# A change to a kernel

A Trainium2 kernel in raw Bass. Each change is traced through the code before it is run; then its result is given, and at the end why.

## The inputs

From the reference program:

~~~python
D_MODEL = 1024
BATCH = 1
SEQ = 512
DEPTH = 2
N_MIXERS = 2
S5_GROUP = 16
S5_GROUPS = D_MODEL // S5_GROUP
S5_STATE = 64
N_HEADS = 16
HEAD_DIM = D_MODEL // N_HEADS
IDX_HEADS = 8
IDX_DIM = 64
TOPK_MAX = 256
Q_BLOCK = 128
ROPE_THETA = 10000.0
D_FF = ((8 * D_MODEL // 3 + 255) // 256) * 256
N_S5 = (DEPTH + 1) // 2
N_DSA = DEPTH // 2
DSA_PROJ = 3 * D_MODEL + IDX_HEADS * IDX_DIM + IDX_DIM + IDX_HEADS
EPS = 1e-6
DEPTH_2 = 1
HEAD_DIM_2 = 64
MEM_LEN = 256
NORM_EPS = 1e-6
NEG = -1e30
SCALE = HEAD_DIM_2 ** -0.5
A_HEADS = 4
A_CONFIGS = ((128, 1), (512, 4), (2048, 16))
B_HEADS = 4
SB_BLOCK = 128
C_HEADS = 4
C_KV_HEADS = 2
C_WINDOW = 128
D_HEADS = 4
MOBA_BLOCK = 256
MOBA_TOPK = 3
MOBA_QCHUNK = 16
BAND_BLOCK = 128
REL_BUCKETS = 32
REL_MAX_DIST = 2048
A_BIAS_LO = 0
C_BIAS_LO = A_HEADS
D_BIAS_LO = A_HEADS + C_HEADS
REL_HEADS = A_HEADS + C_HEADS + D_HEADS
X_HEADS = 4
X_HEAD_DIM = 64
X_W = X_HEADS * X_HEAD_DIM
X_SCALE = X_HEAD_DIM ** -0.5
def setup_inputs(seed=0):
    out = dict(first_inputs(seed))
    for name, value in second_inputs(seed + 1).items():
        if name != "x":
            out[name + "_2"] = value
    return out
def setup_inputs(seed=0):
    import zlib
    import numpy as np
    out = dict(_drawn_inputs(seed))
    spreads = {}
    factors = {'s5_lambda_re': 8.0,
     'dsa_q_norm': 8.0,
     'dsa_k_norm': 8.0,
     'g_mix_2': 3.471,
     'g_group_2': 4.552,
     'sinks_2': 8.0,
     'g_cross_2': 8.0,
     'g_mem_2': 8.0,
     'g_mlp_2': 4.118,
     'g_final_2': 2.745}
    for name, (base, spread) in spreads.items():
        noise = np.random.default_rng([zlib.crc32(name.encode()), seed]).standard_normal(out[name].shape)
        drawn = base * np.exp(spread * noise) if base else spread * noise
        out[name] = jnp.asarray(drawn.astype(out[name].dtype))
    for name, factor in factors.items():
        out[name] = (out[name] * factor).astype(out[name].dtype)
    return out
~~~

## The kernel

This version passes the check below. Parts that the changes do not touch are left out, as marked.

~~~python
from contextlib import ExitStack
import numpy as np
import concourse.bass as bass
from concourse import mybir
F32 = mybir.dt.float32
F32R = mybir.dt.float32r
I32 = mybir.dt.int32
ALU = mybir.AluOpType
ACT = mybir.ActivationFunctionType
AX = mybir.AxisListType
P = 128
S = 512
# ... lines 13 to 15 left out
EPS = 1e-6
NEG = -1e30
G, GH, GP = 64, 16, 64
CH = P // GH
# ... lines 20 to 26 stand in the diff
TOPK = min(256, S // 4)
ROUNDS = TOPK // 8
DSA_W = 3 * D + NI * HD + HD + NI
FF = 2816
FT = FF // P
# ... lines 32 to 35 left out
NREL = 12
BUCKETS = 32
BIAS_W = S + P - 1
SLOT = 2048
GAINS = ["norm_mix0", "norm_mix1", "norm_ffn0", "norm_ffn1", "g_mix", "g_cross", "g_mem", "g_mlp", "g_group"]
def shape_constants():
    f = np.float32
    row, col = np.arange(P)[:, None], np.arange(P)[None, :]
    masks = np.stack([np.where(col <= row, 0, NEG), col >= row, col < row], 1).astype(f)
# ... lines 45 to 47 left out
    rope = np.stack([np.concatenate([cos, cos], 1), np.concatenate([-sin, sin], 1)])
    rope = np.ascontiguousarray(rope.reshape(2, TB, P, HD).transpose(2, 0, 1, 3))
# ... lines 50 to 54 left out
    basis = np.zeros((BUCKETS + 3, BIAS_W), f)
    basis[bucket, np.arange(BIAS_W)] = 1
    basis[BUCKETS] = np.where(times > 0, np.log(np.maximum(times, 1)), NEG)
    basis[BUCKETS + 1] = np.where((dist >= 0) & (dist < 128), 0, NEG)
    basis[BUCKETS + 2] = np.where(dist >= 0, 0, NEG)
# ... lines 60 to 67 stand in the diff
FFN_SLOT = [8, 61]
FFN_DOWN = [4, 4, 4, 4, 4, 2]
DSA_SLOT = 42
WO_SLOT = 57
# ... lines 72 to 76 left out
MLP_SLOT = [115, 131]
SLOTS = 147
FFN_TILE, HIN_TILE, MEM_TILE, XQ_TILE, MLP_TILE = [0, 22], 44, 52, 53, [54, 62]
GLU_PANEL, FFN_PANEL, DSA_PANEL, WO_PANEL, HIN_PANEL = 0, [4, 16], 6, 14, 18
MEM_PANEL, HOUT_PANEL, XO_PANEL, MLP_PANEL = 20, 21, 23, [25, 27]
FFN_HID, MLP_HID = [0, 22], [44, 52]
def program(nc, w, out):
    with ExitStack() as ctx:
        def sem(name):
            return ctx.enter_context(nc.semaphore(name))
# ... lines 87 to 92 left out
        w_hi = fixed("w_hi", [P, 2, SLOT], F32R)
        w_lo = fixed("w_lo", [P, 2, SLOT], F32R)
        arena = fixed("arena", [P, 2 * FT * S])
        spare = fixed("spare", [P, 3072])
        ident = fixed("ident", [P, P])
        masks = fixed("masks", [P, 3, P])
        sign = fixed("sign", [P, 1])
# ... lines 100 to 114 left out
        rope = fixed("rope", [P, 2, TB, HD])
        rope_q = fixed("rope_q", [P, 2, TB, HD])
        rope_k = fixed("rope_k", [P, 2, TB, HD])
# ... lines 118 to 124 left out
        PS = ctx.enter_context(nc.psum_tensor("PS", [P, 8, 512], F32))
        KB = 1024
# ... lines 127 to 129 left out
        def place(name, where, at, shape, dt=F32):
            return nc.alloc_sbuf_tensor_at(name, shape, dt, offset=region_at[where] + at)
# ... lines 132 to 134 left out
        tab_c = place("tab_c", "arena", 32 * KB, [P, G, NC])
        tab_s = place("tab_s", "arena", 48 * KB, [P, G, NC])
        b_n = place("b_n", "arena", 64 * KB, [P, G, GH])
        b_s = place("b_s", "arena", 68 * KB, [P, G, GH])
# ... lines 139 to 145 stand in the diff
        pw_is = place("pw_is", "spare", 6912, [P, G, CH + 1])
        uT = place("uT", "x_hi", 0, [P, G, NC])
        nat_b = place("nat_b", "x_lo", 0, [G, 3, GP, GH])
        nat_c = place("nat_c", "x_hi", 0, [P, NB, 3, GP])
# ... lines 150 to 170 stand in the diff
        glu_v = place("glu_v", "spare", 2 * KB, [P, 2, 256])
# ... lines 172 to 177 stand in the diff
        tmp_a = place("tmp_a", "x_res", 4 * KB, [P, GB, CH + 1, GH])
        diag = place("diag", "rope_q", 0, [P, TB, P])
        x_out = place("x_out", "x_lo", 0, [P, TB, D])
        hT_hi = place("hT_hi", "arena", 0, [P, FT, S], F32R)
# ... lines 182 to 213 left out
        basis = place("basis", "spare", 0, [BUCKETS + 3, BIAS_W])
        table = place("table", "spare", 3 * KB, [BUCKETS + 3, NREL])
# ... lines 216 to 226 left out
        w_raw = [sem("w_raw0"), sem("w_raw1")]
        w_rounded, w_split, w_used = sem("w_rounded"), sem("w_split"), sem("w_used")
        t_free, t_first = sem("t_free"), sem("t_first")
        n_free, n_ready = sem("n_free"), sem("n_ready")
        hid_act, hid_hi, hid_done = sem("hid_act"), sem("hid_hi"), sem("hid_done")
        row_sq, row_rstd, row_mean, row_norm = sem("row_sq"), sem("row_rstd"), sem("row_mean"), sem("row_norm")
        turned, x_hi_done, x_lo_done = sem("turned"), sem("x_hi_done"), sem("x_lo_done")
        glu_sig, glu_done = sem("glu_sig"), sem("glu_done")
# ... lines 235 to 250 stand in the diff
            sem("head_sq_done"), sem("head_sum"), sem("head_rstd"), sem("head_norm"), sem("head_sin"), sem("head_cos"), sem("head_done"))
        head_t, head_t_sb = sem("head_t"), sem("head_t_sb")
        ki_squared = sem("ki_squared")
        ki_sq, ki_rs, ki_done, ki_t, ki_t_sb = sem("ki_sq"), sem("ki_rs"), sem("ki_done"), sem("ki_t"), sem("ki_t_sb")
        idx_dot, idx_relu, idx_sum, idx_chosen = sem("idx_dot"), sem("idx_relu"), sem("idx_sum"), sem("idx_chosen")
        q_padded, at_dot, at_logit, at_max, at_prob, at_turn, at_turn_sb, at_pv, at_inv, at_out = (
            sem("q_padded"), sem("at_dot"), sem("at_logit"), sem("at_max"), sem("at_prob"), sem("at_turn"),
            sem("at_turn_sb"), sem("at_pv"), sem("at_inv"), sem("at_out"))
        ld_bias, bias_row, bias_row_sb, bias_out, ld_bias_t = (
            sem("ld_bias"), sem("bias_row"), sem("bias_row_sb"), sem("bias_out"), sem("ld_bias_t"))
        grp_sq, grp_rstd, grp_norm = sem("grp_sq"), sem("grp_rstd"), sem("grp_norm")
        ld_mem, mem_sq, mem_rstd, mem_norm, ld_last = sem("ld_mem"), sem("mem_sq"), sem("mem_rstd"), sem("mem_norm"), sem("ld_last")
        gains_t, gains_sb = sem("gains_t"), sem("gains_sb")
# ... lines 264 to 300 left out
        def _(sp):
# ... lines 302 to 423 left out
            sp.dma_start(g_last[:, :], w["g_final_2"].rearrange("(a d) -> a d", a=1).broadcast_to([P, D])).then_inc(ld_last, 16)
# ... lines 425 to 444 left out
        def _(pool):
            steps = [0]
            def link(ins):
                ins.then_inc(p_step, 1)
                steps[0] += 1
                pool.wait_ge(p_step, steps[0])
# ... lines 451 to 453 left out
            pool.memset(one[:, :], 1.0).then_inc(const_set, 1)
            pool.wait_ge(ld_const, 16 * 2)
            for half in range(2):
                link(pool.tensor_scalar(half_mask[:, half:half + 1], sign[:, :], 1.0 - 2 * half, 0.0, ALU.mult, ALU.max))
# ... lines 458 to 539 stand in the diff
            def split_run(g0, n):
                for g in range(g0, g0 + n):
                    if g < SLOTS:
                        split_rest(g, g % 2)
            def norm_rstd(n):
# ... lines 545 to 551 stand in the diff
            def ffn_split(layer):
                g0 = FFN_SLOT[layer] + 2
                with pool.Fori(0, FT // 2) as i:
# ... lines 555 to 566 left out
            def head_cosine(e, table, tb):
# ... lines 568 to 573 left out
                pool.tensor_tensor(head_c[:, e % 2, :].rearrange("p (h d) -> p h d", d=HD),
                                   head_n[:, e % 3, :].rearrange("p (h d) -> p h d", d=HD),
                                   table[:, 0, tb, :].unsqueeze(1).broadcast_to([P, 8, HD]), ALU.mult).then_inc(head_cos, 1)
# ... lines 577 to 655 left out
                split_run(g0 + MT // 2, MT // 2)
            norm_rstd(6)
        @block.scalar
# ... lines 659 to 664 stand in the diff
            def link(ins):
                ins.then_inc(a_step, 1)
                steps[0] += 1
                act.wait_ge(a_step, steps[0])
            def square(first, last):
                act.wait_ge(ld_x, 16)
                for s in range(first, last):
                    if s >= 1:
                        act.wait_ge(s5_sq, s)
                    act.activation(junk[:, :], xp[:, s, :], ACT.Square, accum_out=ssq[0:NC, s:s + 1]).then_inc(s5_sq, 1)
            act.wait_ge(s5_nat, 1)
            act.activation(small[:, 1:3, :].rearrange("p a g -> p (a g)"), PS[:, 0, 0:2 * G], ACT.Copy).then_inc(s5_nat_sb, 1)
            act.wait_ge(s5_nat, 2)
            act.activation(b_n[:, :, :].rearrange("p g h -> p h g"),
                           PS[:, 1:3, :].rearrange("p b (h g) -> p (b h) g", g=G), ACT.Copy).then_inc(s5_nat_sb, 1)
            act.wait_ge(s5_nat, 3)
            act.activation(b_s[:, :, :].rearrange("p g h -> p h g"),
                           PS[:, 3:5, :].rearrange("p b (h g) -> p (b h) g", g=G), ACT.Copy).then_inc(s5_nat_sb, 1)
            act.wait_ge(s5_ang, 1)
            act.activation(small[:, 12, :], small[:, 11, :], ACT.Sin).then_inc(s5_sin, 1)
            act.activation(small[:, 13, :], small[:, 11, :], ACT.Sin, scale=0.5).then_inc(s5_sin, 1)
            square(0, CH)
            act.dma_start(masks[:, :, :], w["c_masks"]).then_inc(ld_late, 16)
# ... lines 688 to 690 left out
                act.dma_start(gain_rows[row:row + n, :], w[name].rearrange("a (k p) -> (a k) p", p=P)).then_inc(ld_late, 16)
                row += n
            act.dma_start(rope[:, :, :, :], w["c_rope"]).then_inc(ld_qk, 16)
# ... lines 694 to 699 stand in the diff
            act.activation(c_s[:, 0:G // 2, :].rearrange("p g h -> p (g h)"), PS[:, 7, :], ACT.Copy).then_inc(s5_nat_sb, 1)
            act.wait_ge(s5_nat, 6)
            act.activation(c_s[:, G // 2:G, :].rearrange("p g h -> p (g h)"), PS[:, 1, :], ACT.Copy).then_inc(s5_nat_sb, 1)
            act.wait_ge(gains_t, 1)
            act.activation(gains[:, :], PS[:, 0, 0:len(GAINS) * KT], ACT.Copy).then_inc(gains_sb, 1)
            act.wait_ge(s5_rstd, 1)
            for s in range(CH):
                act.activation(u[:, :, s, :], xp[:, s, :].rearrange("p (g h) -> p g h", h=GH), ACT.Copy,
                               scale=rstd[0:NC, s:s + 1]).then_inc(s5_u, 1)
            def gelu(b):
                act.wait_ge(s5_y, b + 1)
                act.activation(y[:, b, :, :].rearrange("p t (g h) -> p g t h", h=GH),
                               PS[0:NC, 6:8, :].rearrange("p b (g t h) -> p (b g) t h", t=CH, h=GH), ACT.Gelu_apprx_tanh).then_inc(s5_gelu, 1)
            def decay_out(b):
# ... lines 714 to 742 stand in the diff
                    o, i = dst[:, k, 0:width], PS[:, k % banks, 0:width]
                    if view:
                        o, i = view(o, i)
                    act.activation(o, i, ACT.Copy, scale=1.0 if gain is None else gains[:, gain * KT + k:gain * KT + k + 1]).then_inc(x_hi_done, 1)
            def round_slot(g, par, use):
# ... lines 748 to 750 left out
                act.activation(w_hi[:, par, :], raw[:, par, :], ACT.Copy).then_inc(w_rounded, 1)
# ... lines 752 to 756 left out
            act.wait_ge(s5_v, NB)
# ... lines 758 to 775 left out
            def norm_sq(n, sem_x, value):
                for tb in range(TB):
# ... lines 778 to 780 left out
                    act.activation(sq_junk[:, :], x_res[:, tb, :], ACT.Square, accum_out=ssq[:, tb:tb + 1]).then_inc(row_sq, 1)
# ... lines 782 to 784 left out
            def ffn_act(layer):
                g0, t0, h0 = FFN_SLOT[layer], FFN_TILE[layer], FFN_HID[layer]
# ... lines 787 to 965 left out
            for part in range(MLP_PARTS):
                g0, t0, h0 = MLP_SLOT[part], MLP_TILE[part], MLP_HID[part]
# ... lines 968 to 980 left out
        def _(dve):
            steps = [0]
            def link(ins):
                ins.then_inc(v_step, 1)
                steps[0] += 1
                dve.wait_ge(v_step, steps[0])
            def pt(i):
                return small[:, i, :]
            tt, ts, stt = dve.tensor_tensor, dve.tensor_scalar, dve.scalar_tensor_tensor
            dve.wait_ge(const_set, 1)
# ... lines 991 to 1006 left out
            dve.wait_ge(s5_nat_sb, 1)
# ... lines 1008 to 1012 left out
            link(dve.tensor_copy(pt(6), pt(5).bitcast(I32)))
            link(stt(pt(9), pt(6), -6.28125, pt(9), ALU.mult, ALU.add))
            link(stt(pt(9), pt(6), -1.9353071795864769e-3, pt(9), ALU.mult, ALU.add))
            ts(pt(11), pt(9), 3.1415925, -3.1415925, ALU.min, ALU.max).then_inc(s5_ang, 1)
# ... lines 1017 to 1023 stand in the diff
            link(dve.memset(pw_i[:, :, 0], 0.0))
            link(tt(pt(4), pt(8), pt(8), ALU.mult))
            link(tt(pt(4), pt(4), pt(4), ALU.mult))
            link(tt(r8[:, :], pt(4), pt(4), ALU.mult))
# ... lines 1028 to 1033 left out
            link(tt(pt(16), pw_i[:, :, 1], pt(2), ALU.mult))
            link(tt(pt(15), pt(15), pt(16), ALU.add))
            link(tt(pt(15), pt(15), pt(4), ALU.mult))
            link(tt(pt(16), pw_i[:, :, 1], pt(1), ALU.mult))
# ... lines 1038 to 1057 stand in the diff
                link(tt(s1, x_r, y_i, ALU.mult))
                link(tt(s2, x_i, y_r, ALU.mult))
                link(tt(o_i, s1, s2, ALU.add))
            for lo, n, e in ((1, 1, 1), (1, 2, 2), (1, 4, 4)):
                cmul(pw_r[:, :, lo + e:lo + e + n], pw_i[:, :, lo + e:lo + e + n],
# ... lines 1063 to 1099 stand in the diff
                o = out_a[b % 3]
                gs = slice(GB * b, GB * b + GB)
# ... lines 1102 to 1108 stand in the diff
            def input_map(b):
                gs = slice(GB * b, GB * b + GB)
                p_re, p_im = (t[:, gs, 0:CH][:, :, ::-1].unsqueeze(3).broadcast_to([P, GB, CH, GH]) for t in (pw_r, pw_is))
                if b >= 1:
                    dve.wait_ge(s5_int, b)
                    dve.wait_ge(s5_outa, b)
# ... lines 1115 to 1153 stand in the diff
                    dve.wait_ge(x_hi_done, j0 + k + 1)
                    o, h, i = lo[:, k, 0:width], f32(hi[:, k, 0:width]), PS[:, k % banks, 0:width]
                    if view:
                        (o, i), (h, i) = view(o, i), view(h, i)
                        tt(o, i, h, ALU.subtract).then_inc(x_lo_done, 1)
                    else:
                        s = 1.0 if gain is None else gains[:, gain * KT + k:gain * KT + k + 1]
                        stt(o, i, s, h, ALU.mult, ALU.subtract).then_inc(x_lo_done, 1)
            turn_lo(0, KT, view=chunk_view)
            def norm_row(n, tb):
                dve.wait_ge(row_rstd, TB * n + tb + 1)
                if n == 6:
                    dve.wait_ge(ld_last, 16)
                    stt(x_out[:, tb, :], x_res[:, tb, :], rstd[:, tb:tb + 1], g_last[:, :], ALU.mult, ALU.mult).then_inc(x_final, 1)
                    return
                ts(diag[:, tb, :], ident[:, :], rstd[:, tb:tb + 1], None, ALU.mult).then_inc(row_norm, 1)
# ... lines 1170 to 1177 left out
            for e in range(4 * TB):
# ... lines 1179 to 1183 left out
                tt(xs, xs, glu_v[:, e % 2, :], ALU.add).then_inc(glu_done, 1)
# ... lines 1185 to 1187 left out
            def add_panel(ni, g_done, cols, extra=0, norm=None):
                for tb in range(TB):
# ... lines 1190 to 1193 left out
                    tt(x_res[:, tb, cols], x_res[:, tb, cols], PS[:, 4 + tb, :], ALU.add).then_inc(n_free, 1)
                    if norm is not None:
                        norm_after(norm, tb)
            def ffn_dve(layer):
                t0, h0 = FFN_TILE[layer], FFN_HID[layer]
# ... lines 1199 to 1241 left out
            def head_sine(e, table, tb):
                pi = e // TB
# ... lines 1244 to 1311 left out
            for j in range(4):
                table = rope_q if j < 2 else rope_k
# ... lines 1314 to 1339 left out
            def attend_dve(units, u0, stick=False):
                n = len(units)
                for t in range(n + 3):
                    if t < n:
                        cols, add, sink = units[t][1].shape[1], units[t][2], units[t][6]
# ... lines 1345 to 1403 left out
            for j in range(2):
                for tb in range(TB):
# ... lines 1406 to 1410 left out
                    tt(xs, xs, PS[:, 4 + tb, :], ALU.add).then_inc(n_free, 1)
# ... lines 1412 to 1414 left out
            for part in range(MLP_PARTS):
                g0, t0, h0 = MLP_SLOT[part], MLP_TILE[part], MLP_HID[part]
                with dve.Fori(0, MT // 4) as i:
                    for j in range(2):
# ... lines 1419 to 1421 left out
                        dve.wait_ge(t_free, i * 2 + (t0 + j + 3))
                        tt(gb, gb, gb, ALU.mult).then_inc(hid_act, 1)
                        dve.wait_ge(hid_act, i * 2 + (h0 + j + 1))
                        dve.tensor_copy(hi, gb).then_inc(hid_hi, 1)
                        dve.wait_ge(hid_hi, i * 2 + (h0 + j + 1))
                        tt(hT_lo[:, bass.ds(i * 4 + 2 * j, 2), :], gb, f32(hi), ALU.subtract).then_inc(hid_done, 1)
# ... lines 1428 to 1432 left out
        def _(pe):
            mm, tr = pe.matmul, pe.transpose
# ... lines 1435 to 1450 left out
            for b in range(NB // 2):
                ins = tr(PS[:, 7, P * b:P * b + P], nat_c[:, b, 1:3, :].rearrange("g a p -> g (a p)"), ident[:, :])
            ins.then_inc(s5_nat, 1)
            pe.wait_ge(s5_nat_sb, 2)
# ... lines 1455 to 1481 stand in the diff
                pe.wait_ge(s5_skip, 1)
                for g in range(GB):
                    o = PS[0:GH, g // 4, P * (g % 4):P * (g % 4) + P]
                    mm(o, b_n[:, GB * b + g, :], out_a[b % 3][:, g, 0:CH, :].rearrange("p t h -> p (t h)"), start=True, stop=False)
                    ins = mm(o[:, 0:GH], ident[0:GH, 0:GH], skip[:, GB * b + g, :], start=False, stop=True)
                ins.then_inc(s5_lag, 1)
            def s5_in(b):
                pe.wait_ge(s5_int_sb, b + 1)
# ... lines 1490 to 1501 stand in the diff
                    pe.wait_ge(s5_lag_sb, 1)
                if q == 2:
                    pe.wait_ge(s5_int_sb, 1)
                for g in range(GB):
                    ins = tr(PS[:, q, NC * g:NC * g + NC], u[:, GB * q + g, :, :].rearrange("p t h -> p (t h)"), id64)
# ... lines 1507 to 1512 stand in the diff
                    if b >= 4:
                        pe.wait_ge(x_lo_done, b - 3)
                    for s in range(CH):
# ... lines 1516 to 1527 stand in the diff
                for n, (a, c) in enumerate(((wgt_hi, x_hi), (wgt_lo, x_hi), (wgt_hi, x_lo))):
                    ins = mm(o, a if weights_stay else c, c if weights_stay else a,
                             start=first and n == 0, stop=last and n == 2)
# ... lines 1531 to 1589 left out
            def ffn_pe(layer, turns):
                g0, t0, h0 = FFN_SLOT[layer], FFN_TILE[layer], FFN_HID[layer]
# ... lines 1592 to 1729 left out
            for part in range(MLP_PARTS):
                g0, t0, h0 = MLP_SLOT[part], MLP_TILE[part], MLP_HID[part]
# ... lines 1732 to 1763 left out
~~~

## The check

Each version is built for the chip and then run in the instruction-level simulator with its race detector on. The run must end, and the outputs must be finite and agree with the reference within bounds. A version can fail by a data race, a semaphore race, a deadlock, NaN or inf, wrong values, a read of memory that it has not written, or a refusal by the build. The simulator fills memory that was never written with NaN and refuses most reads of bytes that still belong to an earlier tile. The race detector takes semaphore waits and drains, with what follows from them, as order. Queue order serves between TensorE's matmuls and transposes, except in the row-tile case below; on another engine it does not order a compute instruction's write after an earlier compute instruction's read, whatever the distance. It also counts as data races, when nothing orders them, two engines on one PSUM bank and 32-partition quadrant, reads included; two matmuls from different row tiles of one tiling mode into one bank and quadrant; and two Pool instructions in which different Q7 cores both read or both write the same 16 partitions, the cores being counted from each operand's start partition. A wait on an engine's compute instruction covers its earlier compute instructions. Most reads of SBUF or PSUM bytes last written under another tensor's name are refused, padding included.

## Change 1, to the kernel above

~~~diff
--- before.py
+++ after.py
@@ -20,7 +20,7 @@
 NC = S // CH
 GB = P // GH
 NB = G // GB
-POOL_TABLES = 3
+TABS = 4
 HD = 64
 NH = 16
 NI = 8
@@ -60,8 +60,10 @@
     pick = np.zeros((3, NREL), f)
     pick[np.arange(NREL) // 4, np.arange(NREL)] = 1
     sign = np.where(np.arange(P) < GP, 1, -1).astype(f)[:, None]
+    swap = np.roll(np.eye(P, dtype=f), GP, 1)
+    rot = np.concatenate([-sign * swap, sign * swap, swap, np.broadcast_to(np.arange(NC, dtype=f), (P, NC))], 1)
     return {
-        "c_ident": np.eye(P, dtype=f), "c_masks": masks, "c_rope": rope, "c_basis": basis, "c_pick": pick,
+        "c_rot": np.ascontiguousarray(rot), "c_ident": np.eye(P, dtype=f), "c_masks": masks, "c_rope": rope, "c_basis": basis, "c_pick": pick,
         "c_sign": sign,
     }
 GLU_SLOT, GLU_SLOTS = 0, 8
@@ -139,7 +141,7 @@
         c_n = place("c_n", "arena", 72 * KB, [P, G, GH])
         c_s = place("c_s", "arena", 76 * KB, [P, G, GH])
         decay = place("decay", "arena", 80 * KB, [P, GB, NC])
-        tmp_b = place("tmp_b", "arena", 82 * KB, [P, GB, CH, GH])
+        small = place("small", "arena", 82 * KB, [P, 18, G])
         pw_r = place("pw_r", "spare", 0, [P, G, CH + 1])
         pw_i = place("pw_i", "spare", 2304, [P, G, CH + 1])
         pw_rs = place("pw_rs", "spare", 4608, [P, G, CH + 1])
@@ -150,21 +152,15 @@
         nat_l = place("nat_l", "x_lo", 12 * KB, [G, 2, 2, GP])
         out_a = [place("out_a0", "x_lo", 0, [P, GB, CH + 1, GH]), place("out_a1", "x_res", 8704, [P, GB, CH + 1, GH]),
                  place("out_a2", "raw", 8 * KB, [P, GB, CH + 1, GH])]
-        out_b = place("out_b", "w_lo", 12 * KB, [P, GB, CH, GH])
         in_w = place("in_w", "x_lo", 4608, [P, GB, CH, GH])
-        small = place("small", "w_hi", 0, [P, 32, G])
         in_t = place("in_t", "w_hi", 0, [P, GB, 2, GP])
-        in_s = place("in_s", "w_hi", 4 * KB, [P, GB, 2, GP])
         taps = place("taps", "w_hi", 8 * KB, [P, GB, CH, GH])
         lag = place("lag", "w_hi", 12 * KB, [GH, GB, CH, GH])
         bar = place("bar", "w_lo", 0, [P, 2, G, GH])
         prod1 = place("prod1", "w_lo", 0, [P, G, NC // 4])
         prod2 = place("prod2", "w_lo", 4 * KB, [P, G, NC // 4])
-        part1 = place("part1", "w_lo", 0, [P, GB, NC // 2])
-        part2 = place("part2", "w_lo", 4 * KB, [P, GB, NC // 2])
-        spin_p = place("spin_p", "spare", 9216, [P, 6, G])
-        half_p = [place("half_p0", "x_lo", 8704, [P, (G - GB * POOL_TABLES) * NC // 4]), place("half_p1", "x_lo", 12 * KB, [P, (G - GB * POOL_TABLES) * NC // 4])]
-        spin = place("spin", "rope_q", 0, [P, 6, G])
+        rot = place("rot", "rope_k", 0, [P, 3 * P + NC])
+        turns_i = place("turns_i", "arena", 48 * KB, [P, G, NC], I32)
         v1 = place("v1", "w_lo", 0, [P, GB, NC])
         v2 = place("v2", "w_lo", 2 * KB, [P, GB, NC])
         glu_sg = place("glu_sg", "spare", 0, [P, 2, 256])
@@ -172,6 +168,7 @@
         z = place("z", "w_lo", 4 * KB, [P, GB, NC])
         cz = place("cz", "w_lo", 8 * KB, [P, GB, NC])
         sz = place("sz", "w_lo", 10 * KB, [P, GB, NC])
+        states = place("states", "w_lo", 12 * KB, [P, GB, NC])
         skip = place("skip", "x_res", 0, [GH, G, GH])
         junk = place("junk", "x_res", 4 * KB, [NC, D])
         g_row = place("g_row", "x_res", 8 * KB, [P, D])
@@ -235,16 +232,16 @@
         v_step, a_step, p_step = sem("v_step"), sem("a_step"), sem("p_step")
         ld_x, ld_lam, ld_b, ld_c, ld_rows, ld_const, ld_late, ld_res, stored = (
             sem("ld_x"), sem("ld_lam"), sem("ld_b"), sem("ld_c"), sem("ld_rows"), sem("ld_const"), sem("ld_late"), sem("ld_res"), sem("stored"))
-        s5_q, s5_b_read, s5_bs_read, s5_bs = (
-            sem("s5_q"), sem("s5_b_read"), sem("s5_bs_read"), sem("s5_bs"))
-        const_set = sem("const_set")
+        s5_bs_read, s5_bn, s5_swap, s5_bs = sem("s5_bs_read"), sem("s5_bn"), sem("s5_swap"), sem("s5_bs")
+        const_set, ld_rot = sem("const_set"), sem("ld_rot")
         s5_sq, s5_rstd, s5_u, s5_ut, s5_ut_sb = sem("s5_sq"), sem("s5_rstd"), sem("s5_u"), sem("s5_ut"), sem("s5_ut_sb")
         s5_nat, s5_nat_sb, s5_ang, s5_sin = sem("s5_nat"), sem("s5_nat_sb"), sem("s5_ang"), sem("s5_sin")
-        s5_par, s5_outa, s5_outb, s5_inw, s5_dec, s5_skip = sem("s5_par"), sem("s5_outa"), sem("s5_outb"), sem("s5_inw"), sem("s5_dec"), sem("s5_skip")
-        s5_step, s5_spin, s5_tab, s5_half = sem("s5_step"), sem("s5_spin"), sem("s5_tab"), sem("s5_half")
+        s5_outa, s5_inw, s5_dec, s5_skip = sem("s5_outa"), sem("s5_inw"), sem("s5_dec"), sem("s5_skip")
+        s5_turns, s5_half_sin, s5_first = sem("s5_turns"), sem("s5_half_sin"), sem("s5_first")
         s5_lag, s5_lag_sb, s5_taps, s5_zero = sem("s5_lag"), sem("s5_lag_sb"), sem("s5_taps"), sem("s5_zero")
-        s5_int, s5_int_sb, s5_v, s5_rot, s5_cz, s5_y, s5_gelu = (
-            sem("s5_int"), sem("s5_int_sb"), sem("s5_v"), sem("s5_rot"), sem("s5_cz"), sem("s5_y"), sem("s5_gelu"))
+        s5_int, s5_int_sb, s5_v, s5_rot, s5_w, s5_cz, s5_x, s5_x_sb, s5_y, s5_gelu = (
+            sem("s5_int"), sem("s5_int_sb"), sem("s5_v"), sem("s5_rot"), sem("s5_w"), sem("s5_cz"), sem("s5_x"), sem("s5_x_sb"),
+            sem("s5_y"), sem("s5_gelu"))
         x_final = sem("x_final")
         ld_qk, qk_tables = sem("ld_qk"), sem("qk_tables")
         head_sq_done, head_sum, head_rstd, head_norm, head_sin, head_cos, head_done = (
@@ -458,82 +455,12 @@
             def rsqrt(dst, src, n, scale, parts=P):
                 link(pool.tensor_scalar(dst, src, scale, EPS, ALU.mult, ALU.add))
                 return pool.tensor_tensor(dst, dst, half_neg[0:parts, 0:n], ALU.pow)
-            pool.wait_ge(s5_q, 1)
-            pool.wait_ge(s5_nat_sb, 3)
-            q_re, q_im = (small[:, i, :].unsqueeze(2).broadcast_to([P, G, GH]) for i in (15, 16))
-            b_im = tmp_b[:, :, :, :].rearrange("p a k h -> p (a k) h")
-            pool.tensor_tensor(b_im, b_n[:, :, :], q_im, ALU.mult).then_inc(s5_b_read, 1)
-            pool.wait_ge(s5_bs_read, 1)
-            link(pool.tensor_tensor(b_s[:, :, :], b_s[:, :, :], q_re, ALU.mult))
-            pool.wait_ge(s5_b_read, 1)
-            link(pool.tensor_tensor(b_s[:, :, :], b_s[:, :, :], b_im, ALU.add))
             pool.wait_ge(s5_sq, CH)
             rsqrt(rstd[0:NC, 0:CH], ssq[0:NC, 0:CH], CH, 1.0 / D, NC).then_inc(s5_rstd, 1)
             pool.wait_ge(ld_rows, 32)
             gain = g_row[:, :].rearrange("p (g h) -> p g h", h=GH)
             link(pool.tensor_tensor(skip[:, :, :], skip[:, :, :], gain[0:GH], ALU.mult))
-            pool.tensor_tensor(b_s[:, :, :], b_s[:, :, :], gain, ALU.mult).then_inc(s5_bs, 1)
             pool.tensor_tensor(skip[:, :, :], skip[:, :, :], ident[0:GH, 0:GH].unsqueeze(1).broadcast_to([GH, G, GH]), ALU.mult).then_inc(s5_skip, 1)
-            def output_rest(b):
-                gs = slice(GB * b, GB * b + GB)
-                cn = c_n[:, gs, :].unsqueeze(2).broadcast_to([P, GB, CH, GH])
-                cs = c_s[:, gs, :].unsqueeze(2).broadcast_to([P, GB, CH, GH])
-                pr = pw_r[:, gs, 1:CH + 1].unsqueeze(3).broadcast_to([P, GB, CH, GH])
-                pi = pw_is[:, gs, 1:CH + 1].unsqueeze(3).broadcast_to([P, GB, CH, GH])
-                if b >= 1:
-                    pool.wait_ge(s5_y, b)
-                link(pool.tensor_tensor(out_b[:, :, :, :], cn, pi, ALU.mult))
-                link(pool.tensor_tensor(tmp_b[:, :, :, :], cs, pr, ALU.mult))
-                pool.tensor_tensor(out_b[:, :, :, :], out_b[:, :, :, :], tmp_b[:, :, :, :], ALU.subtract).then_inc(s5_outb, 1)
-                pool.wait_ge(s5_outb, b + 1)
-            def rotated(o_r, o_i, x_r, x_i, y_r, y_i, groups, n):
-                y_r, y_i = (y.unsqueeze(2).broadcast_to([P, groups, n]) for y in (y_r, y_i))
-                h0, h1 = (h[:, 0:groups * n].rearrange("p (g n) -> p g n", n=n) for h in half_p)
-                link(pool.tensor_tensor(h0, x_r, y_r, ALU.mult))
-                link(pool.tensor_tensor(h1, x_i, y_i, ALU.mult))
-                link(pool.tensor_tensor(o_r, h0, h1, ALU.subtract))
-                link(pool.tensor_tensor(h0, x_r, y_i, ALU.mult))
-                link(pool.tensor_tensor(h1, x_i, y_r, ALU.mult))
-                return pool.tensor_tensor(o_i, h0, h1, ALU.add)
-            def spin_at(k):
-                return spin_p[:, 2 * (k % 2), :], spin_p[:, 2 * (k % 2) + 1, :]
-            def squared(k, c0, s0):
-                c1, s1 = spin_at(k + 1)
-                t0, t1 = spin_p[:, 4, :], spin_p[:, 5, :]
-                link(pool.tensor_tensor(t0, c0, c0, ALU.mult))
-                link(pool.tensor_tensor(t1, s0, s0, ALU.mult))
-                link(pool.tensor_tensor(c1, t0, t1, ALU.subtract))
-                link(pool.tensor_tensor(t0, c0, s0, ALU.mult))
-                return pool.tensor_scalar(s1, t0, 2.0, None, ALU.mult)
-            def second_half(b):
-                gs, n = slice(GB * b, GB * b + GB), NC // 2
-                c0, s0 = spin_at(8)
-                rotated(tab_c[:, gs, n:NC], tab_s[:, gs, n:NC], tab_c[:, gs, 0:n], tab_s[:, gs, 0:n],
-                        c0[:, gs], s0[:, gs], GB, n).then_inc(s5_half, 1)
-                pool.wait_ge(s5_half, b)
-            pool.wait_ge(s5_step, 1)
-            squared(0, small[:, 14, :], small[:, 12, :]).then_inc(s5_spin, 1)
-            pool.wait_ge(s5_spin, 1)
-            pool.wait_ge(s5_u, CH)
-            for k in range(1, 3):
-                link(squared(k, *spin_at(k)))
-            gs = slice(GB * POOL_TABLES, G)
-            link(pool.memset(tab_c[:, gs, 0:1], 1.0))
-            link(pool.memset(tab_s[:, gs, 0:1], 0.0))
-            for k in range(3, 8):
-                n = 1 << (k - 3)
-                c0, s0 = spin_at(k)
-                link(rotated(tab_c[:, gs, n:2 * n], tab_s[:, gs, n:2 * n], tab_c[:, gs, 0:n], tab_s[:, gs, 0:n],
-                             c0[:, gs], s0[:, gs], G - GB * POOL_TABLES, n))
-                link(squared(k, c0, s0))
-            pool.wait_ge(s5_par, 1)
-            output_rest(0)
-            pool.wait_ge(s5_tab, 1)
-            second_half(1)
-            for b in range(1, NB):
-                output_rest(b)
-                if b + 1 < NB:
-                    second_half(b + 1)
             def split_rest(g, par):
                 pool.wait_ge(w_rounded, g + 1)
                 pool.tensor_tensor(w_lo[:, par, :], raw[:, par, :], f32(w_hi[:, par, :]), ALU.subtract).then_inc(w_split, 1)
@@ -545,7 +472,7 @@
                 for tb in range(TB):
                     pool.wait_ge(row_sq, TB * n + tb + 1)
                     rsqrt(rstd[:, tb:tb + 1], ssq[:, tb:tb + 1], 1, 1.0 / D).then_inc(row_rstd, 1)
-            pool.wait_ge(s5_cz, NB)
+            pool.wait_ge(s5_x, NB)
             split_run(0, 1 + GLU_SLOTS)
             norm_rstd(0)
             split_run(1 + GLU_SLOTS, 1)
@@ -659,6 +586,7 @@
         def _(act):
             act.dma_start(ident[:, :], w["c_ident"]).then_inc(ld_const, 16)
             act.dma_start(sign[:, :], w["c_sign"]).then_inc(ld_const, 16)
+            act.dma_start(rot[:, :], w["c_rot"]).then_inc(ld_rot, 16)
             act.wait_ge(ld_const, 16 * 2)
             act.activation(warm[:, :], sign[:, :], ACT.Copy)
             steps = [0]
@@ -694,6 +622,8 @@
             for j, name in enumerate(("dsa_q_norm", "dsa_k_norm")):
                 act.dma_start(gain_qk[:, j, :], w[name][0:1, :].broadcast_to([P, HD])).then_inc(ld_qk, 16)
             act.dma_start(sinks[:, :], w["sinks_2"][0:1, :].broadcast_to([P, 4])).then_inc(ld_qk, 16)
+            act.wait_ge(s5_swap, 1)
+            act.activation(b_s[:, :, :].rearrange("p g h -> p (g h)"), PS[:, 3:5, :].rearrange("p b n -> p (b n)"), ACT.Copy).then_inc(s5_bs, 1)
             act.wait_ge(s5_nat, 4)
             act.activation(c_n[:, :, :].rearrange("p g h -> p (g h)"), PS[:, 5:7, :].rearrange("p b n -> p (b n)"), ACT.Copy).then_inc(s5_nat_sb, 1)
             act.wait_ge(s5_nat, 5)
@@ -714,29 +644,47 @@
                 if b >= 1:
                     act.wait_ge(s5_cz, b)
                 act.activation(decay[:, :, 1:NC], r8[:, GB * b:GB * b + GB].unsqueeze(2).broadcast_to([P, GB, NC - 1]), ACT.Copy).then_inc(s5_dec, 1)
-            def maps_out(b):
+            def in_map_out(b):
                 act.wait_ge(s5_int, b + 1)
                 if b >= 1:
                     act.wait_ge(s5_v, b)
-                pt = PS[:, 2:4, :].rearrange("p b (g r q) -> p (b g) r q", r=2, q=GP)
-                act.activation(in_t[:, :, :, :], pt, ACT.Copy)
-                act.activation(in_s[:, :, 0, :], pt[:, :, 1, :], ACT.Copy)
-                act.activation(in_s[:, :, 1, :], pt[:, :, 0, :], ACT.Copy, scale=-1.0).then_inc(s5_int_sb, 1)
+                act.activation(in_t[:, :, :, :], PS[:, 2:4, :].rearrange("p b (g r q) -> p (b g) r q", r=2, q=GP), ACT.Copy).then_inc(s5_int_sb, 1)
+            def lag_out(b):
                 act.wait_ge(s5_lag, b + 1)
                 if b >= 1:
                     act.wait_ge(s5_taps, 16 * CH * b)
                 act.activation(lag[:, :, :, :].rearrange("p g t h -> p (g t h)"),
                                PS[0:GH, 0:2, :].rearrange("p b n -> p (b n)"), ACT.Copy).then_inc(s5_lag_sb, 1)
-            act.wait_ge(s5_spin, 1)
-            maps_out(0)
+            def states_out(b):
+                act.wait_ge(s5_x, b + 1)
+                if b >= 1:
+                    act.wait_ge(s5_y, b)
+                act.activation(states[:, :, :].rearrange("p g c -> p (g c)"), PS[:, 5, :], ACT.Copy).then_inc(s5_x_sb, 1)
+            def table(k):
+                gs = slice(G // TABS * k, G // TABS * (k + 1))
+                act.wait_ge(s5_turns, 1)
+                act.activation(tab_s[:, gs, :], tab_c[:, gs, :], ACT.Sin, scale=6.283185)
+                act.activation(tab_c[:, gs, :], tab_c[:, gs, :], ACT.Sin, scale=3.1415925).then_inc(s5_half_sin, 1)
+                act.wait_ge(s5_half_sin, 2 * k + 1)
+                act.activation(tab_c[:, gs, :], tab_c[:, gs, :], ACT.Square, scale=2.0 ** 0.5).then_inc(s5_half_sin, 1)
+            in_map_out(0)
+            lag_out(0)
             for q in range(8):
                 act.wait_ge(s5_ut, q + 1)
                 act.activation(uT[:, GB * q:GB * q + GB, :].rearrange("p g c -> p (g c)"), PS[:, q, :], ACT.Copy).then_inc(s5_ut_sb, 1)
             decay_out(0)
-            for b in range(1, NB):
-                maps_out(b)
-                decay_out(b)
-                gelu(b - 1)
+            table(0)
+            in_map_out(1)
+            for k in range(1, TABS):
+                table(k)
+            for b in range(NB - 1):
+                lag_out(b + 1)
+                states_out(b)
+                decay_out(b + 1)
+                if b + 2 < NB:
+                    in_map_out(b + 2)
+                gelu(b)
+            states_out(NB - 1)
             def turn_hi(j0, n, gain=None, width=S, dst=xT_hi, view=None, banks=4, k0=0):
                 for k in range(k0, n):
                     act.wait_ge(turned, j0 + k + 1)
@@ -1017,7 +965,7 @@
             dve.wait_ge(s5_sin, 2)
             link(tt(pt(14), pt(13), pt(13), ALU.mult))
             link(ts(pt(14), pt(14), -2.0, 1.0, ALU.mult, ALU.add))
-            dve.memset(decay[:, :, 0:1], 0.0).then_inc(s5_step, 1)
+            dve.memset(decay[:, :, 0:1], 0.0).then_inc(s5_first, 1)
             link(tt(pw_r[:, :, 1], pt(8), pt(14), ALU.mult))
             link(tt(pw_i[:, :, 1], pt(8), pt(12), ALU.mult))
             link(dve.memset(pw_r[:, :, 0], 1.0))
@@ -1038,20 +986,19 @@
             link(tt(pt(17), pt(5), pt(2), ALU.mult))
             link(tt(pt(16), pt(16), pt(17), ALU.subtract))
             link(tt(pt(16), pt(16), pt(4), ALU.mult))
-            ts(pt(16), pt(16), sign[:, 0:1], None, ALU.mult).then_inc(s5_q, 1)
+            link(ts(pt(16), pt(16), sign[:, 0:1], None, ALU.mult))
             qr = pt(15).unsqueeze(2).broadcast_to([P, G, GH])
             qi = pt(16).unsqueeze(2).broadcast_to([P, G, GH])
-            dve.wait_ge(s5_q, 1)
             dve.wait_ge(s5_nat_sb, 3)
             link(tt(bar[:, 0, :, :], b_n[:, :, :], qr, ALU.mult))
             tt(bar[:, 1, :, :], b_s[:, :, :], qi, ALU.mult).then_inc(s5_bs_read, 1)
             dve.wait_ge(s5_bs_read, 1)
-            dve.wait_ge(s5_b_read, 1)
             link(tt(b_n[:, :, :], bar[:, 0, :, :], bar[:, 1, :, :], ALU.subtract))
             dve.wait_ge(ld_rows, 32)
-            link(tt(b_n[:, :, :], b_n[:, :, :], g_row[:, :].rearrange("p (g h) -> p g h", h=GH), ALU.mult))
-            def cmul(o_r, o_i, x_r, x_i, y_r, y_i, n, s1, s2, groups=G):
-                y_r, y_i = (y.unsqueeze(2).broadcast_to([P, groups, n]) for y in (y_r, y_i))
+            tt(b_n[:, :, :], b_n[:, :, :], g_row[:, :].rearrange("p (g h) -> p g h", h=GH), ALU.mult).then_inc(s5_bn, 1)
+            dve.wait_ge(s5_bn, 1)
+            def cmul(o_r, o_i, x_r, x_i, y_r, y_i, n, s1, s2):
+                y_r, y_i = (y.unsqueeze(2).broadcast_to([P, G, n]) for y in (y_r, y_i))
                 link(tt(s1, x_r, y_r, ALU.mult))
                 link(tt(s2, x_i, y_i, ALU.mult))
                 link(tt(o_r, s1, s2, ALU.subtract))
@@ -1063,37 +1010,21 @@
                      pw_r[:, :, lo:lo + n], pw_i[:, :, lo:lo + n], pw_r[:, :, e], pw_i[:, :, e], n,
                      prod1[:, :, 0:n], prod2[:, :, 0:n])
             link(ts(pw_rs[:, :, :], pw_r[:, :, :], sign[:, 0:1], None, ALU.mult))
-            ts(pw_is[:, :, :], pw_i[:, :, :], sign[:, 0:1], -1.0, ALU.mult, ALU.mult).then_inc(s5_par, 1)
-            def spin_pair(k):
-                return spin[:, 2 * (k % 2), :], spin[:, 2 * (k % 2) + 1, :]
-            def square_spin(k, c0, s0):
-                c1, s1 = spin_pair(k + 1)
-                t0, t1 = spin[:, 4, :], spin[:, 5, :]
-                link(tt(t0, c0, c0, ALU.mult))
-                link(tt(t1, s0, s0, ALU.mult))
-                link(tt(c1, t0, t1, ALU.subtract))
-                link(tt(t0, c0, s0, ALU.mult))
-                link(ts(s1, t0, 2.0, None, ALU.mult))
-            square_spin(0, pt(14), pt(12))
-            def chunk_tables():
-                for k in range(1, 3):
-                    square_spin(k, *spin_pair(k))
-                gs = slice(0, GB * POOL_TABLES)
-                link(dve.memset(tab_c[:, gs, 0:1], 1.0))
-                link(dve.memset(tab_s[:, gs, 0:1], 0.0))
-                for k in range(3, 8):
-                    n = 1 << (k - 3)
-                    c0, s0 = spin_pair(k)
-                    cmul(tab_c[:, gs, n:2 * n], tab_s[:, gs, n:2 * n], tab_c[:, gs, 0:n], tab_s[:, gs, 0:n], c0[:, gs], s0[:, gs], n,
-                         prod1[:, gs, 0:n], prod2[:, gs, 0:n], GB * POOL_TABLES)
-                    square_spin(k, c0, s0)
-                gs, n = slice(0, GB), NC // 2
-                c0, s0 = spin_pair(8)
-                cmul(tab_c[:, gs, n:NC], tab_s[:, gs, n:NC], tab_c[:, gs, 0:n], tab_s[:, gs, 0:n], c0[:, gs], s0[:, gs], n,
-                     part1[:, :, :], part2[:, :, :], GB)
-                link(dve.memset(cz[:, :, 0:1], 0.0))
-                dve.memset(sz[:, :, 0:1], 0.0).then_inc(s5_tab, 1)
-                dve.wait_ge(s5_tab, 1)
+            link(ts(pw_is[:, :, :], pw_i[:, :, :], sign[:, 0:1], -1.0, ALU.mult, ALU.mult))
+            cycles = CH / (2 * np.pi)
+            link(ts(pt(10), pt(11), cycles, None, ALU.mult))
+            link(ts(pt(5).bitcast(I32), pt(11), cycles, None, ALU.mult))
+            link(stt(pt(10), pt(5).bitcast(I32), -1.0, pt(10), ALU.mult, ALU.add))
+            def chunk_turns():
+                dve.wait_ge(s5_u, CH)
+                dve.wait_ge(ld_rot, 16)
+                link(tt(tab_c[:, :, :], pt(10).unsqueeze(2).broadcast_to([P, G, NC]), rot[:, 3 * P:3 * P + NC].unsqueeze(1).broadcast_to([P, G, NC]), ALU.mult))
+                link(ts(turns_i[:, :, :], tab_c[:, :, :], 1.0, None, ALU.mult))
+                tt(tab_c[:, :, :], tab_c[:, :, :], turns_i[:, :, :], ALU.subtract).then_inc(s5_turns, 1)
+            def cosines(k):
+                gs = slice(G // TABS * k, G // TABS * (k + 1))
+                dve.wait_ge(s5_half_sin, 2 * k + 2)
+                link(ts(tab_c[:, gs, :], tab_c[:, gs, :], -1.0, 1.0, ALU.mult, ALU.add))
             def over_k(ap, b, n):
                 return ap[:, GB * b:GB * b + GB, :].unsqueeze(2).broadcast_to([P, GB, n, GH])
             def output_map(b):
@@ -1102,7 +1033,7 @@
                 p_re, p_im = (t[:, gs, 0:CH + 1].unsqueeze(3).broadcast_to([P, GB, CH + 1, GH]) for t in (pw_rs, pw_i))
                 if b >= 3:
                     dve.wait_ge(s5_y, b - 2)
-                dve.wait_ge(s5_inw, min(b + 1, NB))
+                dve.wait_ge(s5_inw, b + 1)
                 link(tt(o[:, :, :, :], over_k(c_n, b, CH + 1), p_re, ALU.mult))
                 link(tt(tmp_a[:, :, :, :], over_k(c_s, b, CH + 1), p_im, ALU.mult))
                 tt(o[:, :, :, :], o[:, :, :, :], tmp_a[:, :, :, :], ALU.subtract).then_inc(s5_outa, 1)
@@ -1115,39 +1046,46 @@
                 link(tt(in_w[:, :, :, :], over_k(b_n, b, CH), p_re, ALU.mult))
                 link(tt(tmp_a[:, :, 0:CH, :], over_k(b_s, b, CH), p_im, ALU.mult))
                 tt(in_w[:, :, :, :], in_w[:, :, :, :], tmp_a[:, :, 0:CH, :], ALU.add).then_inc(s5_inw, 1)
-            def chunk_scan(b):
+            def rotate_in(b):
                 gs = slice(GB * b, GB * b + GB)
+                ps_v = PS[:, 4, :].rearrange("p (g c) -> p g c", c=NC)
                 dve.wait_ge(s5_v, b + 1)
                 if b >= 1:
-                    dve.wait_ge(s5_half, b)
-                ps_v = PS[:, 4, :].rearrange("p (g c) -> p g c", c=NC)
-                ps_s = PS[:, 5, :].rearrange("p (g c) -> p g c", c=NC)
-                link(tt(v1[:, :, :], ps_v, tab_c[:, gs, :], ALU.mult))
-                tt(v2[:, :, :], ps_s, tab_s[:, gs, :], ALU.mult).then_inc(s5_rot, 1)
-                dve.wait_ge(s5_rot, b + 1)
-                link(tt(v1[:, :, :], v1[:, :, :], v2[:, :, :], ALU.add))
+                    dve.wait_ge(s5_w, b)
+                tt(v1[:, :, :], ps_v, tab_c[:, gs, :], ALU.mult)
+                tt(v2[:, :, :], ps_v, tab_s[:, gs, :], ALU.mult).then_inc(s5_rot, 1)
+            def scan_chunks(b):
+                gs = slice(GB * b, GB * b + GB)
+                dve.wait_ge(s5_w, b + 1)
                 dve.wait_ge(s5_dec, b + 1)
                 if b >= 1:
                     dve.wait_ge(s5_cz, b)
                 link(dve.tensor_tensor_scan(z[:, :, :].rearrange("p g c -> p (g c)"),
-                                            decay[:, :, :].rearrange("p g c -> p (g c)"),
-                                            v1[:, :, :].rearrange("p g c -> p (g c)"), 0.0, ALU.mult, ALU.add))
+                                            decay[:, :, :].rearrange("p g c -> p (g c)"), PS[:, 5, :], 0.0, ALU.mult, ALU.add))
                 if b >= 1:
-                    dve.wait_ge(s5_y, b)
-                link(tt(cz[:, :, 1:NC], z[:, :, 0:NC - 1], tab_c[:, gs, 0:NC - 1], ALU.mult))
+                    dve.wait_ge(s5_x, b)
+                tt(cz[:, :, 1:NC], z[:, :, 0:NC - 1], tab_c[:, gs, 0:NC - 1], ALU.mult)
                 tt(sz[:, :, 1:NC], z[:, :, 0:NC - 1], tab_s[:, gs, 0:NC - 1], ALU.mult).then_inc(s5_cz, 1)
             dve.wait_ge(s5_bs, 1)
             dve.wait_ge(s5_nat_sb, 6)
             dve.wait_ge(s5_sq, CH)
-            for b in range(2):
-                input_map(b)
-                output_map(b)
-            dve.wait_ge(s5_u, CH)
-            chunk_tables()
+            dve.wait_ge(s5_skip, 1)
+            input_map(0)
+            output_map(0)
+            chunk_turns()
+            input_map(1)
+            output_map(1)
+            link(dve.memset(cz[:, :, 0:1], 0.0))
+            link(dve.memset(sz[:, :, 0:1], 0.0))
+            cosines(0)
             for b in range(NB):
-                chunk_scan(b)
+                rotate_in(b)
                 if b + 2 < NB:
                     input_map(b + 2)
+                if b + 1 < TABS:
+                    cosines(b + 1)
+                scan_chunks(b)
+                if b + 2 < NB:
                     output_map(b + 2)
             def turn_lo(j0, n, gain=None, width=S, hi=xT_hi, lo=xT_lo, view=None, banks=4):
                 for k in range(n):
@@ -1455,27 +1393,31 @@
             for b in range(NB // 2):
                 ins = tr(PS[:, 1, P * b:P * b + P], nat_c[:, NB // 2 + b, 1:3, :].rearrange("g a p -> g (a p)"), ident[:, :])
             ins.then_inc(s5_nat, 1)
+            pe.wait_ge(s5_bn, 1)
+            pe.wait_ge(ld_rot, 16)
+            for b in range(2):
+                ins = mm(PS[:, 3 + b, :], rot[:, 2 * P:3 * P], b_n[:, 32 * b:32 * b + 32, :].rearrange("p g h -> p (g h)"), start=True, stop=True)
+            ins.then_inc(s5_swap, 1)
             pe.wait_ge(ld_late, 16 * 8)
             tr(PS[:, 0, 0:len(GAINS) * KT], gain_rows[:, :], ident[0:len(GAINS) * KT, 0:len(GAINS) * KT]).then_inc(gains_t, 1)
             def s5_out(b):
-                pe.wait_ge(s5_cz, b + 1)
-                pe.wait_ge(s5_outb, b + 1)
+                pe.wait_ge(s5_x_sb, b + 1)
                 pe.wait_ge(s5_taps, 16 * CH * (b + 1))
                 if b >= 1:
                     pe.wait_ge(s5_gelu, b)
                 for g in range(GB):
                     o = PS[0:NC, 6 + g // 4, P * (g % 4):P * (g % 4) + P]
                     mm(o, uT[:, GB * b + g, :], taps[:, g, :, :].rearrange("p t h -> p (t h)"), start=True, stop=False)
-                    mm(o, cz[:, g, :], out_a[b % 3][:, g, 1:CH + 1, :].rearrange("p t h -> p (t h)"), start=False, stop=False)
-                    ins = mm(o, sz[:, g, :], out_b[:, g, :, :].rearrange("p t h -> p (t h)"), start=False, stop=True)
+                    ins = mm(o, states[:, g, :], out_a[b % 3][:, g, 1:CH + 1, :].rearrange("p t h -> p (t h)"), start=False, stop=True)
                 ins.then_inc(s5_y, 1)
-            def s5_maps(b):
+            def s5_in_turn(b):
                 pe.wait_ge(s5_inw, b + 1)
                 if b >= 1:
                     pe.wait_ge(s5_int_sb, b)
                 for g in range(GB):
                     ins = tr(PS[:, 2 + g // 4, P * (g % 4):P * (g % 4) + P], in_w[:, g, :, :].rearrange("p s h -> p (s h)"), ident[:, :])
                 ins.then_inc(s5_int, 1)
+            def s5_lags(b):
                 pe.wait_ge(s5_outa, b + 1)
                 if b >= 1:
                     pe.wait_ge(s5_lag_sb, b)
@@ -1490,12 +1432,23 @@
                 if b >= 1:
                     pe.wait_ge(s5_rot, b)
                 for g in range(GB):
-                    mm(PS[:, 4, NC * g:NC * g + NC], in_t[:, g, :, :].rearrange("p r q -> p (r q)"), uT[:, GB * b + g, :], start=True, stop=True)
-                    ins = mm(PS[:, 5, NC * g:NC * g + NC], in_s[:, g, :, :].rearrange("p r q -> p (r q)"), uT[:, GB * b + g, :], start=True, stop=True)
+                    ins = mm(PS[:, 4, NC * g:NC * g + NC], in_t[:, g, :, :].rearrange("p r q -> p (r q)"), uT[:, GB * b + g, :], start=True, stop=True)
                 ins.then_inc(s5_v, 1)
+            def s5_rotate_in(b):
+                pe.wait_ge(s5_rot, b + 1)
+                if b >= 1:
+                    pe.wait_ge(s5_x_sb, b)
+                mm(PS[:, 5, :], ident[:, :], v1[:, :, :].rearrange("p g c -> p (g c)"), start=True, stop=False)
+                mm(PS[:, 5, :], rot[:, 0:P], v2[:, :, :].rearrange("p g c -> p (g c)"), start=False, stop=True).then_inc(s5_w, 1)
+            def s5_rotate_out(b):
+                pe.wait_ge(s5_cz, b + 1)
+                mm(PS[:, 5, :], ident[:, :], cz[:, :, :].rearrange("p g c -> p (g c)"), start=True, stop=False)
+                mm(PS[:, 5, :], rot[:, P:2 * P], sz[:, :, :].rearrange("p g c -> p (g c)"), start=False, stop=True).then_inc(s5_x, 1)
             pe.wait_ge(s5_nat_sb, 6)
             pe.wait_ge(gains_sb, 1)
-            s5_maps(0)
+            pe.wait_ge(s5_bs, 1)
+            s5_in_turn(0)
+            s5_lags(0)
             pe.wait_ge(s5_u, CH)
             for q in range(8):
                 if q == 0:
@@ -1507,6 +1460,7 @@
                 ins.then_inc(s5_ut, 1)
             pe.wait_ge(s5_ut_sb, 8)
             s5_in(0)
+            s5_in_turn(1)
             def s5_turn(first, last):
                 for b in range(first, last):
                     pe.wait_ge(s5_gelu, b + 1)
@@ -1516,12 +1470,16 @@
                         ins = tr(PS[:, b % 4, NC * s:NC * s + NC], y[:, b, s, :], id64)
                     ins.then_inc(turned, 1)
             for b in range(NB):
+                s5_rotate_in(b)
                 if b + 1 < NB:
-                    s5_maps(b + 1)
                     s5_in(b + 1)
+                    s5_lags(b + 1)
                 else:
                     pe.wait_ge(s5_lag_sb, NB)
                     s5_turn(0, 4)
+                s5_rotate_out(b)
+                if b + 2 < NB:
+                    s5_in_turn(b + 2)
                 s5_out(b)
             s5_turn(4, NB)
             def three(o, wgt_hi, wgt_lo, x_hi, x_lo, weights_stay, first, last):
~~~

### Trace

1. Hunks in order.
- Constants: `POOL_TABLES` goes, `TABS = 4` comes. `c_rot` is [128, 3·128+64].
- Placement:
  - `small` moves to arena 82 KB with 18 rows.
  - `out_b`, `in_s`, `part*`, `spin*`, `half_p` and `tmp_b` go.
  - `rot` lies on rope_k, `turns_i` (I32) on arena 48 KB (the bytes of `tab_s`), `states` on w_lo 12 KB.
- Semaphores: `s5_bn`, `s5_swap`, `ld_rot`, `s5_turns`, `s5_half_sin`, `s5_first`, `s5_w`, `s5_x` and `s5_x_sb` come. `s5_q`, `s5_par`, `s5_outb`, `s5_tab`, `s5_half` and others go.
- Pool: the b_s work, `output_rest` and the table recurrence go; the split waits on `s5_x`.
- ACT: loads `rot`, copies b_s from banks 3:5, gains `lag_out`, `states_out` (bank 5) and `table`.
- DVE: `s5_bn`, `chunk_turns`, `cosines`, `rotate_in`, `scan_chunks`.
- PE: the swap matmul into banks 3 and 4, split map functions, `s5_rotate_in` and `s5_rotate_out` in bank 5, and a two-term `s5_out`.

2. Space and names. `small` is 18·64·4 = 4608 bytes from 83968 to 88576; arena is 2·22·512·4 = 90112 bytes, so it fits. The printed `pt` indices reach 17, the last row; lines 991 to 1012 are partly left out. `rot` needs 448·4 = 1792 bytes in the 2048 of rope_k. When the real rope_k is written is left out. `states` needs 2048 bytes at w_lo 12 KB, the former `out_b` place.

3. Does anything read b_s or banks 3:5 out of order? DVE reads old b_s into `bar[1]` and waits for `s5_bs_read`. It then writes b_n, incrementing `s5_bn`. PE waits `s5_bn` 1, and DVE had already waited `s5_nat_sb` 3, so ACT's earlier reads of banks 3:5 are finished. The two matmuls are 512 fp32 columns each, one bank each. ACT waits `s5_swap` 1 and writes b_s; DVE waits `s5_bs` 1 before `input_map(0)`. These accesses are ordered.

4. Startup waits. ACT waits for `s5_swap` before it serves `s5_nat` 4 to 6. PE issues its printed c transposes before its `s5_bn` wait; they need at most `s5_nat_sb` 2 where printed. DVE's `s5_bn` needs `const_set` 1, `s5_sin` 2, `s5_nat_sb` 3 and the loads. No cycle appears. tmp_a covers x_res 4096 to 8704 and touches g_row (from 8192), skip's gain operand: `dve.wait_ge(s5_skip, 1)` now covers Pool's g_row read, and `s5_sq` 8 covers junk.

5. `chunk_turns`: after `s5_u` 8 and `ld_rot` 16, tab_c = f·c, then `turns_i` is its conversion to I32, then the in-place subtraction. The first two are linked, and the third increments `s5_turns`. ACT waits for it and then writes tab_s over turns_i. DVE's read of turns_i is complete at that increment. All later tab_s reads are of bytes ACT wrote under that name, by quarters of 16 groups.

6. `table(0)` has gs = 0:16. ACT issues:
 - `act.activation(tab_s[:, gs, :], tab_c[:, gs, :], ACT.Sin, scale=6.283185)`, with no increment and no wait after it;
 - `act.activation(tab_c[:, gs, :], tab_c[:, gs, :], ACT.Sin, scale=3.1415925).then_inc(s5_half_sin, 1)`;
 - wait for 1, then Square in place.
 
 The first reads tab_c groups 0:16, 4096 bytes per partition. The second writes exactly those bytes. Is there anything between them? The only wait, `s5_turns` 1, precedes both, and neither `link` nor a semaphore stands between. The check states that on an engine other than TensorE queue order does not order a write after an earlier read. The later `s5_half_sin` wait comes after the write has been issued, so it orders Square, not this pair. This is an unordered write after a read.

7. Do later trips change that? For k = 1, gs = 16:32, the wait for `s5_turns` is already met, and the same two instructions stand side by side. For k = 3, gs = 48:64, the same. Four pairs in all. The Trainium skill's PSUM page calls the ScalarE queue strict FIFO, which concerns issue; it gives no order of completed reads against a later write that the race detector would take. The finding stands.

8. `cosines(k)` waits for 2k+2, the Square of table k: 2, 4, 6, 8. All increments are ACT's, in sequence, and each Square is behind a wait on 2k+1. The next table's first half-Sin gives 2k+3 after it. No ambiguity.

9. Main loop, b = 0.
 - DVE `rotate_in(0)` waits `s5_v` 1, writes v1 and v2, and increments `s5_rot` to 1.
 - PE accumulates into bank 5 and increments `s5_w` to 1.
 - DVE scans from bank 5, one PSUM input with decay in SBUF. The scan is linked, then cz and sz are written and `s5_cz` is 1.
 - PE writes bank 5 again and `s5_x` is 1; ACT's `states_out(0)` gives `s5_x_sb` 1.
 - PE's `s5_rotate_in(1)` waits for that.
 
 Bank 5 has one user at a time. Bank 4: the read by v2 is under `s5_rot`, which covers v1's read, and `s5_in(1)` waits for it.

10. Middle and last trips. At b = 3, ACT takes lag_out(4), states_out(3), decay_out(4), in_map_out(5), gelu(3). PE takes rotate_in(3), s5_in(4), lags(4), rotate_out(3), in_turn(5), s5_out(3). in_map_out(5) needs `s5_int` 6 and `s5_v` 5, both supplied before s5_out(3). DVE's input_map(5) precedes scan_chunks(3), and needs `s5_int` 5 from the previous trip. At b = 7 PE waits `s5_lag_sb` 8, from ACT's lag_out(7) in trip 6. No cycle.

11. Sign of the rotation: lhsT is −sign·swap, so real rows receive +v_im·s and imaginary rows −v_re·s. That is multiplication by c − i·s, and the outward matrix is its inverse. With turns within a half, the Sin arguments stay within π and cos = 1 − 2·sin² comes from Square with scale √2. The numbers look intended to be right, and no NaN source is seen.

12. Pool's split writes w_lo after `s5_x` 8 and `w_rounded`. The protection of `states` at 12 KB against slot 1 rests on the left-out ACT waits (lines 752 to 775), so it is not judged.

13. Weighing: the one fault on printed lines is the missing wait between ACT's full-angle Sin, which reads tab_c, and the in-place half-angle Sin that overwrites it. It is met on every schedule at table 0, since nothing orders the pair. The other new accesses are ordered or hidden. The forecast is that the race detector reports a data race on tab_c.

Verdict before the run: it fails with a data race (chance of passing: 8 in 100).

### Result

The version passed the check.

## Why change 1 passed

A near version failed with a data race:

~~~text
RaceCondition: Single-core race (core 0)
WRITE(tmp_a_91) without proper synchronization with prior op READ(g_row_90) which is Pool instruction #14, but this WRITE is only synchronized with Pool instructions through #8.
Prior Instruction I-856 :  PL TensorTensor wait:S[ld_rows]>=32 out=[dt.float32@skip_88_set:[[1024, 16], [1, 1024]]] in=[dt.float32@skip_88_set:[[1024, 16], [1, 1024]], dt.float32@g_row_90_set:[[1024, 16], [1, 1024]]] op=AluOpType.mult  update:S[p_step]++1
[cut]
~~~

From that version to this one:

~~~diff
--- before.py
+++ after.py
@@ -1070,4 +1070,5 @@
             dve.wait_ge(s5_nat_sb, 6)
             dve.wait_ge(s5_sq, CH)
+            dve.wait_ge(s5_skip, 1)
             input_map(0)
             output_map(0)
~~~

The place most easily broken is the first write of `tmp_a`. It starts at 4 KB in x_res and takes 8·9·16·4 = 4608 bytes, so it ends at 8704. `g_row` starts at 8192, and the two share 512 bytes. Pool reads `g_row` in the linked multiply of `skip` by `gain[0:GH]`, and DVE writes `tmp_a` in `input_map(0)`.

In the kernel before the change, Pool also incremented `s5_bs` on its b_s multiply, issued after that linked read. DVE's `dve.wait_ge(s5_bs, 1)` therefore ordered the read first. The change hands `s5_bs` to ACT, so that protection is gone.

`dve.wait_ge(s5_skip, 1)` restores it. `s5_skip` is incremented by the Pool multiply with `ident`, issued after `link` has waited for the `g_row` read. By the check's rule, a wait on a compute instruction covers its engine's earlier compute instructions.

The near version lacks only this wait. Its message names WRITE `tmp_a` against Pool's READ of `g_row`, instruction #14, with synchronization only through #8. The wait also covers `out_a1`, which starts at 8704 within `g_row` and is written later. It adds no cycle: Pool's printed waits before `s5_skip` are on loads, on `s5_sq` and on its own `p_step`.

The trace in hindsight. The forecast was wrong. Steps 6 and 7 made the verdict out of the two neighbouring Sin activations: one reads `tab_c[:, gs, :]`, the next overwrites it in place. With step 13, which says that the fault is met on every schedule, they took the check's sentence about a write after an earlier read as certain to produce a report. The run reports nothing there. Nothing printed between the two explains it: no semaphore stands there, and `s5_turns` precedes both. Why this pair is accepted is not established, and the pass does not settle it for the chip. By the stated rule the suspicion was reasonable; the certainty was not supported by any message.

Step 4 had already found the real hazard, its overlap at 8192 and the line that closes it. It did not say that the old order came through Pool's increment of `s5_bs`, which the removed Pool lines and the new ACT copy show. Step 13 then left this place unranked.

To carry over. When a semaphore's increment moves to another engine, list every earlier access of the old engine that waits on it used to cover, including buffers that only overlap by address, and find the new wait for each.
